# A change to a kernel

A Trainium2 kernel in Tile. Each change is traced through the code before it is run; then its result is given, and at the end why.

## The inputs

From the reference program:

~~~python
D_MODEL = 1024
BATCH = 1
SEQ = 1024
DEPTH = 1
CHUNK = 64
Q_BLOCK = 128
SB_WIDTH = D_MODEL // 2
SB_HEAD_DIM = 64
SB_HEADS = SB_WIDTH // SB_HEAD_DIM
ML_WIDTH = D_MODEL - SB_WIDTH
ML_HEADS = 4
ML_HEAD_DIM = ML_WIDTH // ML_HEADS
MIX_WIDTH = SB_WIDTH + ML_WIDTH
CONV_WIDTH = 4
IN_SIZES = (SB_WIDTH, SB_WIDTH, SB_WIDTH, 2 * ML_WIDTH, ML_WIDTH, ML_WIDTH, ML_HEADS, ML_HEADS)
IN_WIDTH = 3 * SB_WIDTH + 4 * ML_WIDTH + 2 * ML_HEADS
PEER_HEADS = 8
PEER_NKEYS = 128
PEER_EXPERTS = PEER_NKEYS * PEER_NKEYS
PEER_TOPK = 16
PEER_QDIM = 256
PEER_HALF = PEER_QDIM // 2
PEER_TOKEN_BLOCK = 128
N_MOD = 6
EPS = 1e-6
kernel_name = "hybrid_stickbreak_mlstm_peer_adaln"
_drawn_inputs = setup_inputs
def setup_inputs(seed: int = 0) -> dict:
    key = jax.random.key(seed)
    ks = jax.random.split(key, 20)
    nrm = jax.random.normal
    D = D_MODEL
    return {
        "x": nrm(ks[0], (BATCH, SEQ, D), jnp.float32),
        "c": nrm(ks[1], (BATCH, D), jnp.float32),
        "w_ada": nrm(ks[2], (DEPTH, D, N_MOD * D), jnp.float32) * (0.5 * D ** -0.5),
        "b_ada": nrm(ks[3], (DEPTH, N_MOD * D), jnp.float32) * 0.02,
        "g_norm1": 1.0 + 0.02 * nrm(ks[4], (DEPTH, D), jnp.float32),
        "w_in": nrm(ks[5], (DEPTH, D, IN_WIDTH), jnp.float32) * D ** -0.5,
        "b_igate": 0.1 * nrm(ks[6], (DEPTH, ML_HEADS), jnp.float32),
        "b_fgate": 3.0 + 3.0 * jax.random.uniform(ks[7], (DEPTH, ML_HEADS), jnp.float32),
        "conv_w": nrm(ks[8], (DEPTH, CONV_WIDTH, 2 * ML_WIDTH), jnp.float32) * CONV_WIDTH ** -0.5,
        "g_q_sb": 1.0 + 0.02 * nrm(ks[9], (DEPTH, SB_HEAD_DIM), jnp.float32),
        "g_k_sb": 1.0 + 0.02 * nrm(ks[10], (DEPTH, SB_HEAD_DIM), jnp.float32),
        "g_out_sb": 1.0 + 0.02 * nrm(ks[11], (DEPTH, SB_HEADS, SB_HEAD_DIM), jnp.float32),
        "g_out_ml": 1.0 + 0.02 * nrm(ks[12], (DEPTH, ML_HEADS, ML_HEAD_DIM), jnp.float32),
        "w_out": nrm(ks[13], (DEPTH, MIX_WIDTH, D), jnp.float32) * MIX_WIDTH ** -0.5,
        "g_norm2": 1.0 + 0.02 * nrm(ks[14], (DEPTH, D), jnp.float32),
        "w_q_peer": nrm(ks[15], (DEPTH, D, PEER_HEADS * PEER_QDIM), jnp.float32) * D ** -0.5,
        "sub_keys": nrm(ks[16], (DEPTH, PEER_HEADS, 2, PEER_NKEYS, PEER_HALF), jnp.float32) * PEER_HALF ** -0.5,
        "expert_u": nrm(ks[17], (DEPTH, PEER_EXPERTS, D), jnp.float32) * D ** -0.5,
        "expert_v": nrm(ks[18], (DEPTH, PEER_EXPERTS, D), jnp.float32),
    }
def setup_inputs(seed=0):
    import zlib
    import numpy as np
    out = dict(_drawn_inputs(seed))
    spreads = {}
    factors = {'g_norm1': 4.454,
     'b_igate': 200.0,
     'g_q_sb': 7.626,
     'g_k_sb': 7.393,
     'g_out_sb': 50.415,
     'g_out_ml': 81.545,
     'g_norm2': 15.128}
    for name, (base, spread) in spreads.items():
        noise = np.random.default_rng([zlib.crc32(name.encode()), seed]).standard_normal(out[name].shape)
        drawn = base * np.exp(spread * noise) if base else spread * noise
        out[name] = __import__('jax').numpy.asarray(drawn.astype(out[name].dtype))
    for name, factor in factors.items():
        out[name] = (out[name] * factor).astype(out[name].dtype)
    return out
~~~

## The kernel

This version passes the check below. Parts that the changes do not touch are left out, as marked.

~~~python
from contextlib import ExitStack
from itertools import islice
import concourse.bass as bass
import concourse.tile as tile
from concourse import mybir
from concourse.masks import make_identity
F32 = mybir.dt.float32
F32R = mybir.dt.float32r
BF16 = mybir.dt.bfloat16
I32 = mybir.dt.int32
U32 = mybir.dt.uint32
AF = mybir.ActivationFunctionType
ALU = mybir.AluOpType
AX = mybir.AxisListType
P = 128
S = 1024
D = 1024
KB = D // P
H = 512
NT = S // P
ND = 640
TG = ND // P
NG = NT - TG
GRP = [(0, 320), (320, 320)]
SETS = [(0, 5), (5, 3)]
CUTS = [[(0, 384), (384, 256)], [(0, 384)]]
UNITS = [(0, 3), (3, 2), (5, 3)]
CW = 384
TB = 32
BB = 4
ACT_HOT = (1, 3, 5, 7)
NB = 128
GB = 2
EPS = 1e-6
NEG = -1e30
NSEL = 128
CNT = [16, 8, 5, 4, 3, 2, 2, 2] + [1] * 8
START = [sum(CNT[:r]) for r in range(17)]
NCAND = START[16]
def weave(*parts):
    live = [[g, 0, n] for g, n in parts]
    while live:
        x = min(live, key=lambda x: (x[1] + 0.5) / x[2])
        x[1] += 1
        if next(x[0], live) is live:
            live.remove(x)
def chain(*gs):
    for g in gs:
        yield from g
def run(g):
    for _ in g:
        pass
class Kernel:
    def __init__(self, ctx, tc, a, outs, dbg=None):
        self.ctx, self.tc, self.nc, self.a, self.outs, self.dbg = ctx, tc, tc.nc, a, outs, dbg
    def split(self, src, hi, lo, hi_eng="s", lo_eng="v"):
        nc = self.nc
        if hi_eng == "s":
            nc.scalar.copy(hi, src)
        else:
            nc.vector.tensor_copy(hi, src)
        e = nc.vector if lo_eng == "v" else nc.gpsimd
        e.tensor_sub(lo, src, hi.bitcast(F32))
    def mm3(self, out, sh, sl, mh, ml, start, stop, skip=False):
        mm = self.nc.tensor.matmul
        mm(out, sh, mh, start=start, stop=False, skip_group_check=skip)
        mm(out, sh, ml, start=False, stop=False, skip_group_check=skip)
        mm(out, sl, mh, start=False, stop=stop, skip_group_check=skip)
    def dump(self, name, ap, sl=None):
        if self.dbg and name in self.dbg:
            dst = self.dbg[name]
            self.nc.sync.dma_start(dst if sl is None else dst[sl], ap)
    def consts(self):
        nc, a = self.nc, self.a
        c = self.cp = self.ctx.enter_context(self.tc.tile_pool(name="const", bufs=1))
        self.ident = c.tile([P, P], F32, name="ident")
        make_identity(nc, self.ident)
        ones = self.ones = c.tile([P, P], F32, name="ones")
        nc.gpsimd.memset(ones, 1.0)
        self.ones_r = c.tile([P, P], F32R, name="ones_r")
        nc.vector.tensor_copy(self.ones_r, ones)
        tmp = c.tile([P, P], F32, name="tmpc")
        nc.gpsimd.affine_select(out=tmp, in_=ones, pattern=[[-1, P]], base=0, channel_multiplier=1,
                                compare_op=ALU.is_ge, fill=0.0)
        self.tri_r = c.tile([P, P], F32R, name="tri_r")
        nc.vector.tensor_copy(self.tri_r, tmp)
        self.cot_r = c.tile([P, P], F32R, name="cot_r")
# ... lines 88 to 90 left out
        self.neg_strict = c.tile([P, P], F32, name="neg_strict")
        nc.gpsimd.affine_select(out=self.neg_strict, in_=zeros, pattern=[[1, P]], base=-1, channel_multiplier=-1,
                                compare_op=ALU.is_ge, fill=NEG)
        self.neg_causal = c.tile([P, P], F32, name="neg_causal")
        nc.gpsimd.affine_select(out=self.neg_causal, in_=zeros, pattern=[[1, P]], base=0, channel_multiplier=-1,
                                compare_op=ALU.is_ge, fill=NEG)
        self.mean64 = c.tile([P, P], F32, name="mean64")
# ... lines 98 to 100 left out
        self.mean128 = c.tile([P, P], F32, name="mean128")
        nc.gpsimd.memset(self.mean128, 1.0 / 128)
        self.eps = c.tile([P, 1], F32, name="eps")
        nc.gpsimd.memset(self.eps, EPS)
        small = {}
        for n, shape in (("g1c", [P, KB]), ("g2c", [P, KB]), ("b_ada_c", [P, 48]), ("gq", [P, 1]), ("gk", [P, 1]),
                         ("gsb", [P, 4]), ("gml", [P, 4]), ("convT", [P, KB, 4]), ("bif", [P, 1])):
            t = c.tile(shape, F32, name=n)
# ... lines 109 to 112 left out
        self.starts = c.tile([P, 16], F32, name="starts")
        for r in range(16):
            nc.gpsimd.memset(self.starts[:, r : r + 1], float(START[r]))
        self.iota = c.tile([P, P], F32, name="iota")
        nc.gpsimd.iota(self.iota, pattern=[[1, P]], base=0, channel_multiplier=0, allow_small_or_imprecise_dtypes=True)
        self.rows = c.tile([P, 2, 16, 16], BF16, name="rows")
        nc.vector.tensor_copy(self.rows[:, 0], self.starts.unsqueeze(2).to_broadcast([P, 16, 16]))
        nc.vector.tensor_copy(self.rows[:, 1], self.iota[:, 0:16].unsqueeze(2).to_broadcast([P, 16, 16]))
        self.iota_b = c.tile([P, P, 4], BF16, name="iota_b")
        nc.vector.tensor_copy(self.iota_b, self.iota.unsqueeze(2).to_broadcast([P, P, 4]))
        self.mean1024 = c.tile([P, P], F32, name="mean1024")
        nc.gpsimd.memset(self.mean1024, 1.0 / D)
        self.mod = c.tile([P, 48], F32, name="mod")
        self.mod_q = c.tile([P, 2, 48], F32, name="mod_q")
        self.scol = c.tile([P, KB], F32, name="scol")
        self.scol2 = c.tile([P, KB], F32, name="scol2")
    def mod_part(self, pool, lo, hi):
        nc, a = self.nc, self.a
        n = D // 2
        for m in range(lo, hi):
            for q in range(2):
                qs = slice(q * n, (q + 1) * n)
                w = pool.tile([P, n], F32, tag="ada", name=f"wada{m}_{q}", bufs=1)
# ... lines 136 to 142 left out
    def mod_rest(self, pool):
        nc = self.nc
        yield from self.mod_part(pool, 16, 48)
        nc.vector.scalar_tensor_tensor(out=self.scol2, in0=self.mod[:, 32:40], scalar=1.0, in1=self.g2c, op0=ALU.add,
                                       op1=ALU.mult)
        nc.sync.dma_start(self.g2_d.rearrange("(i p) -> p i", p=P), self.mod[:, 40:48])
    def sigmoid(self, out, x, t, mul=False):
        nc = self.nc
        nc.scalar.activation(t, x, AF.Abs)
        nc.scalar.activation(t, t, AF.Exp, scale=-1.0)
        nc.scalar.activation(t, t, AF.Ln, bias=1.0)
        nc.vector.scalar_tensor_tensor(out=t, in0=x, scalar=0.0, in1=t, op0=ALU.min, op1=ALU.subtract)
        if mul:
            nc.scalar.activation(t, t, AF.Exp)
            nc.vector.scalar_tensor_tensor(out=out, in0=t, scalar=float(mul), in1=x, op0=ALU.mult, op1=ALU.mult)
        else:
            nc.scalar.activation(out, t, AF.Exp)
    def rsqrt_wide(self, ms, tag, n=H, pool=None):
        nc, w = self.nc, pool or self.wk
        y = w.tile([P, H], F32, tag="rw_y", name=f"rwy{tag}", bufs=2)[:, :n]
        nc.scalar.activation(y, ms, AF.Ln, bias=self.eps[:, 0:1])
        nc.scalar.activation(y, y, AF.Exp, scale=-0.5)
        t = w.tile([P, H], F32, tag="rw_t", name=f"rwt{tag}", bufs=1)[:, :n]
        nc.scalar.activation(t, y, AF.Square)
        nc.vector.scalar_tensor_tensor(out=t, in0=ms, scalar=self.eps[:, 0:1], in1=t, op0=ALU.add, op1=ALU.mult)
        nc.vector.tensor_scalar(out=t, in0=t, scalar1=-0.5, scalar2=1.5, op0=ALU.mult, op1=ALU.add)
        nc.vector.tensor_mul(y, y, t)
        return y
    def weights(self, src, name):
        w = self.wp
        wh = w.tile([P, KB, 128], F32R, tag="wh", name=f"wh{name}", bufs=2)
        wl = w.tile([P, KB, 128], F32R, tag="wl", name=f"wl{name}", bufs=2)
        for q in range(4):
            ks = slice(2 * q, 2 * q + 2)
            wf = w.tile([P, 2, 128], F32, tag="wf", name=f"wf{name}_{q}", bufs=3)
            self.nc.sync.dma_start(wf, src[:, ks])
            self.split(wf, wh[:, ks], wl[:, ks], "s", "g")
        return wh, wl
    def start(self, hp, st):
        nc, a, pp = self.nc, self.a, self.pp
        xs = st.tile([P, KB, S], F32, tag="xs", name="xs")
        self.hh = hp.tile([P, KB, S], F32R, tag="hh", name="hh")
        self.hl = hp.tile([P, KB, S], F32R, tag="hl", name="hl")
        for f in range(2):
            fs = slice(f * H, f * H + H)
            ms = pp.tile([P, H], F32, tag="z", name=f"msx{f}")
            for k in range(KB):
                nc.sync.dma_start(xs[:, k, fs], a["xT"][:, k, fs])
                sq = st.tile([P, H], F32, tag="sq", name=f"sqx{f}_{k}", bufs=3)
# ... lines 192 to 194 left out
            for k in range(KB):
                if not f:
                    for m in (k, 8 + k):
                        w = st.tile([P, D], F32, tag="ada", name=f"wada{m}", bufs=4)
# ... lines 199 to 209 left out
                u = st.tile([P, H], F32, tag="u", name=f"u{f}_{k}", bufs=3)
                nc.vector.scalar_tensor_tensor(out=u, in0=xs[:, k, fs], scalar=self.scol[:, k : k + 1], in1=r,
                                               op0=ALU.mult, op1=ALU.mult)
                self.shifted(u, self.mod[:, k : k + 1], self.hh[:, k, fs], self.hl[:, k, fs])
    def shifted(self, u, shift, hi, lo):
        nc = self.nc
        nc.scalar.activation(hi, u, AF.Identity, bias=shift)
        nc.vector.scalar_tensor_tensor(out=lo, in0=u, scalar=shift, in1=hi.bitcast(F32), op0=ALU.add,
                                       op1=ALU.subtract)
    def feat(self, nb, name):
        wh, wl = self.weights(self.a["w_in"][nb], name)
        for f in range(2):
            fs = slice(f * H, f * H + H)
            ps = self.pp.tile([P, H], F32, tag="mm", name=f"ip{name}_{f}")
            for k in range(KB):
                self.mm3(ps, wh[:, k], wl[:, k], self.hh[:, k, fs], self.hl[:, k, fs], k == 0, k == KB - 1)
            yield f, ps
    def parts(self, tag, name):
        w = self.wk
        return [w.tile([P, ND], F32R, tag=tag + x, name=f"{tag}{x}{name}", bufs=2) for x in "hl"]
    def keep(self, src, f, parts, kv, q):
        nc = self.nc
        n = min(H, ND - f * H)
        es = slice(f * H, f * H + n)
        if kv is not None:
            nc.sync.dma_start(kv[:, 4 * f : 4 * f + 4, 0], src.rearrange("p (i n) -> p i n", n=P))
        elif f:
            nc.sync.dma_start(q, src[:, n:])
        self.split(src[:, :n], parts[0][:, es], parts[1][:, es], "s", "g")
    def proj_sb(self, p):
        nc, w, pp = self.nc, self.wk, self.pp
        kv = []
        for isk in (1, 0):
            qk = self.parts("qk"[isk], f"s{p}")
            for f, ps in self.feat(isk * 4 + p, f"{'qk'[isk]}{p}"):
                nm = f"{'qk'[isk]}{p}_{f}"
                sq = w.tile([P, H], F32, tag="sq", name=f"sq{nm}", bufs=1)
                nc.scalar.activation(sq, ps, AF.Square)
                q = w.tile([P, H], F32, tag="kst", name=f"n{nm}", bufs=4)
                nc.scalar.copy(q, ps)
                ms = pp.tile([P, H], F32, tag="mm", name=f"ms{nm}")
                nc.tensor.matmul(ms, self.mean64, sq, start=True, stop=True)
                r = self.rsqrt_wide(ms, nm)
                g = self.gk if isk else self.gq
                nc.vector.scalar_tensor_tensor(out=q, in0=q, scalar=g[:, 0:1], in1=r, op0=ALU.mult, op1=ALU.mult)
                self.keep(q, f, qk, self.kvs_d[p] if isk else None, self.qs_d[p])
                yield
            kv += qk
        v = self.parts("v", f"s{p}")
        yield from self.proj_v(8 + p, f"v{p}", v, self.kvs_d[p])
        self.kv["s", p] = kv + [x.rearrange("p (i n) -> p i n", n=P) for x in v]
    def proj_v(self, nb, name, v, dst):
        nc, w = self.nc, self.wk
        for f, ps in self.feat(nb, name):
            t = w.tile([P, H], F32, tag="kst", name=f"{name}_{f}", bufs=4)
            nc.scalar.copy(t, ps)
            tp = self.pp.tile([P, H], F32, tag="mm", name=f"t{name}_{f}")
# ... lines 267 to 269 left out
            t = w.tile([P, H], F32, tag="kst", name=f"d{name}_{f}", bufs=4)
# ... lines 271 to 276 left out
    def proj_ml(self, h):
        nc, w = self.nc, self.wk
        kv = []
        for isk in (1, 0):
            b = 4 * isk + h
            tail = None
            hi, lo = self.parts("qk"[isk], f"m{h}")
            kv += [hi, lo]
            for f, ps in self.feat(12 + b, f"c{b}"):
                fs = slice(f * H, f * H + H)
                cr = w.tile([P, H + 3], F32, tag="cr", name=f"craw{b}_{f}", bufs=2)
# ... lines 288 to 293 left out
                ca = w.tile([P, H], F32, tag="kst", name=f"cacc{b}_{f}", bufs=4)
# ... lines 295 to 298 left out
                t = w.tile([P, H], F32, tag="kst", name=f"csig{b}_{f}", bufs=4)
                self.sigmoid(ca, ca, t, 128.0 ** -0.5 if isk else 1.0)
                self.keep(ca, f, (hi, lo), self.kvm_d[h] if isk else None, self.qm_d[h])
                yield
        v = self.parts("v", f"m{h}")
        yield from self.proj_v(20 + h, f"vm{h}", v, self.kvm_d[h])
        self.kv["m", h] = kv + [x.rearrange("p (i n) -> p i n", n=P) for x in v]
    def proj_o(self, h):
        nc, w = self.nc, self.wk
        for f, ps in self.feat(24 + h, f"o{h}"):
            o = w.tile([P, H], F32, tag="kst", name=f"o{h}_{f}", bufs=4)
            t = w.tile([P, H], F32, tag="kst", name=f"osig{h}_{f}", bufs=4)
            nc.scalar.copy(o, ps)
            self.sigmoid(o, o, t)
            nc.sync.dma_start(self.o_d[h][:, f * H : f * H + H], o)
            yield
    def gates(self):
        nc, w, pp, c = self.nc, self.wk, self.pp, self.cp
        sel = w.tile([4, 4, P], F32, tag="sq", name="sel", bufs=1)
# ... lines 318 to 320 left out
        gi = w.tile([4, S], F32, tag="gi", name="gi", bufs=1)
        lf = w.tile([4, S], F32, tag="lf", name="lf", bufs=1)
        al = w.tile([4, S], F32, tag="al", name="al", bufs=1)
        m = w.tile([4, S], F32, tag="gm", name="gm", bufs=1)
        for fh, ps in self.feat(28, "g"):
            fs = slice(H * fh, H * fh + H)
            nc.scalar.activation(gi[:, fs], ps[0:4], AF.Identity, bias=self.bif[0:4, 0:1])
            f = w.tile([36, H], F32, tag="W", name=f"gf{fh}", bufs=2)
            nc.scalar.activation(f[32:36], ps[32:36], AF.Identity, bias=self.bif[32:36, 0:1])
            fa = w.tile([36, H], F32, tag="L", name=f"gfa{fh}", bufs=3)
# ... lines 331 to 346 left out
        ups = pp.tile([P, H], F32, tag="z", name="ups")
        for i in range(NT):
            nc.tensor.transpose(ups[:, 4 * i : 4 * i + 4], gi[:, i * P : (i + 1) * P], self.ident[0:4, 0:4])
        self.ucol = c.tile([P, NT, 4], F32, name="ucol")
        nc.vector.tensor_copy(self.ucol, ups[:, 0 : 4 * NT].rearrange("p (i h) -> p i h", h=4))
        tps = pp.tile([P, H], F32, tag="z", name="tps")
        ends = w.tile([4, NT], F32, tag="gend", name="gend", bufs=1)
# ... lines 354 to 356 left out
        tot = c.tile([P, NT, 4], F32, name="tot")
        nc.vector.tensor_copy(tot, tps[:, 0 : 4 * NT].rearrange("p (h i) -> p i h", i=NT))
        self.bias = {}
        for T in range(1, NT):
            B = c.tile([P, T, 4], F32, name=f"B{T}")
# ... lines 362 to 367 left out
    def stick_step(self, c, j, k, q, v):
        nc, w, pp = self.nc, self.ak, self.pp
        mm = nc.tensor.matmul
        t0, width, q0, C, Y, name = c
        nb = (t0 + width) // P
        nm = f"{name}_{j}"
# ... lines 374 to 376 left out
        z = [pp.tile([P, H], F32, tag="z", name=f"z{nm}_{e}")[:, :n] for e in range(2)]
        ts = slice(q0 + off, q0 + width)
        for i, (kx, qx) in enumerate(((k[0], q[0]), (k[0], q[1]), (k[1], q[0]))):
            for e in range(2):
                r = slice(64 * e, 64 * e + 64)
                mm(z[e], kx[r], qx[r, ts], start=i == 0, stop=i == 2)
        new = lambda t, b, dt=F32: w.tile([P, 2, 256], dt, tag=t, name=f"{t}{nm}", bufs=b)[:, :, :n]
        zs, L = new("zs", 3), new("L", 3)
        for e in range(2):
            if diag:
                nc.vector.tensor_add(zs[:, e, 0:P], z[e][:, 0:P], self.neg_strict)
            if n > P or not diag:
                fs = slice(P if diag else 0, n)
                (nc.vector.tensor_copy if e else nc.scalar.copy)(zs[:, e, fs], z[e][:, fs])
# ... lines 391 to 394 left out
        Lh, Ll = new("Lh", 2, F32R), new("Ll", 2, F32R)
        self.split(L, Lh, Ll, "v", "g")
        Cl = C[:, :, off:]
        mm(Cl, self.tri_r, Lh, start=first, stop=False, skip_group_check=True)
        mm(Cl, self.tri_r, Ll, start=False, stop=True, skip_group_check=True)
        W = new("W", 2)
        nc.vector.tensor_sub(W, zs, Cl)
        if not last:
            mm(Cl, self.cot_r, Lh, start=False, stop=False, skip_group_check=True)
            mm(Cl, self.cot_r, Ll, start=False, stop=True, skip_group_check=True)
        nc.scalar.activation(W, W, AF.Exp)
        Wh, Wl = new("Wh", 2, F32R), new("Wl", 2, F32R)
        self.split(W, Wh, Wl, "v", "g")
        self.mm3(Y[:, :, off:], v[0], v[1], Wh, Wl, first, last, True)
    def stick(self, p, u):
        nc, w, pp = self.nc, self.ak, self.pp
        s0, n0 = SETS[u][0] * P, SETS[u][1] * P
        y = w.tile([P, n0], F32, tag="yo", name=f"ysb{p}_{u}", bufs=1)
        def open_(t0, n):
            C, Y = [pp.tile([P, 2, 256], F32, tag=t, name=f"{t}{p}_{t0}")[:, :, :n] for t in "Cy"]
            return t0, n, 0 if u else t0, C, Y, f"{p}_{t0}"
        def close(c):
            t0, n, _, _, Y, _ = c
            for e in range(2):
                es = slice(64 * e, 64 * e + 64)
                nc.scalar.copy(y[es, t0 - s0 : t0 - s0 + n], Y[es, e])
        if u:
            q = self.load_q(self.qs_d[p], f"s{p}")
            kv = self.stream(self.kvs_d[p], f"s{p}")
            cs = [list(open_(896, 128)), list(open_(640, 256))]
            cs[0][2] = 256
            for j in range(7, -1, -1):
                k, v = kv(j)
                for c in cs:
                    if j * P < c[0] + c[1]:
                        self.stick_step(c, j, k, q, v)
                        yield
            for c in cs:
                close(c)
        else:
            kh, kl, qh, ql, vh, vl = self.kv["s", p]
            def run_(cs):
                for t0, n in cs:
                    c = open_(t0, n)
                    for j in range((t0 + n) // P - 1, -1, -1):
                        js = slice(j * P, (j + 1) * P)
                        self.stick_step(c, j, (kh[:, js], kl[:, js]), (qh, ql), (vh[:, j], vl[:, j]))
                        yield
                    close(c)
            live = [run_([(512, 128)]), run_([(256, 256), (0, 256)])]
            while live:
                for g in list(live):
                    if next(g, live) is live:
                        live.remove(g)
                    else:
                        yield
        for c0, n in CUTS[u]:
            cs = slice(c0, c0 + n)
            yf = y[:, cs]
            sq = w.tile([P, H], F32, tag="sq", name=f"sqy{p}_{u}_{c0}", bufs=1)[:, :n]
            nc.scalar.activation(sq, yf, AF.Square)
            ms = pp.tile([P, H], F32, tag="z", name=f"msy{p}_{u}_{c0}")[:, :n]
            nc.tensor.matmul(ms, self.mean64, sq, start=True, stop=True)
            r = self.rsqrt_wide(ms, f"y{p}_{u}_{c0}", n, w)
            nc.vector.scalar_tensor_tensor(out=yf, in0=yf, scalar=self.gsb[:, p : p + 1], in1=r, op0=ALU.mult,
                                           op1=ALU.mult)
            self.dump("ysb", yf, (slice(p * P, (p + 1) * P), slice(s0 + c0, s0 + c0 + n)))
            nc.sync.dma_start(self.mix_d[u][p][:, cs], yf)
            yield
    def load_q(self, src, nm):
        nc, w = self.nc, self.ak
        n = S - ND
        raw = w.tile([P, n], F32, tag="qraw", name=f"qraw{nm}", bufs=1)
        nc.sync.dma_start(raw, src)
        hi, lo = [w.tile([P, n], F32R, tag=f"q{x}", name=f"q{x}r{nm}", bufs=2) for x in "hl"]
        self.split(raw, hi, lo, "s", "g")
        return hi, lo
    def stream(self, src, nm):
        nc, w = self.nc, self.ak
        got = {}
        def get(j):
            if j // 2 not in got:
                i = j // 2
                raw = w.tile([P, 2, 2, P], F32, tag="kvr", name=f"kvr{nm}_{i}", bufs=2)
                nc.sync.dma_start(raw, src[:, 2 * i : 2 * i + 2])
                got[i] = [w.tile([P, 2, 2, P], F32R, tag=f"kv{x}", name=f"kv{x}{nm}_{i}", bufs=2) for x in "hl"]
                self.split(raw, got[i][0], got[i][1], "s", "g")
            hi, lo = got[j // 2]
            return [(hi[:, j % 2, x], lo[:, j % 2, x]) for x in range(2)]
        return get
    def mlstm(self, h, u):
        nc, w, pp = self.nc, self.ak, self.pp
        f = u == 2
        if f:
            qh, ql = self.load_q(self.qm_d[h], f"m{h}")
            kv = self.stream(self.kvm_d[h], f"m{h}")
        else:
            kh, kl, qh, ql, vh, vl = self.kv["m", h]
            kv = lambda j: [(x[:, j * P : (j + 1) * P] for x in (kh, kl)), (x[:, j] for x in (vh, vl))]
        t0, n = UNITS[u][0] * P, UNITS[u][1] * P
        q0 = 0 if f else t0
        fs = slice(t0, t0 + n)
        nb = (t0 + n) // P
        nmh = f"m{h}_{u}"
        dmb = w.tile([P, CW], F32, tag="dmb", name=f"dmb{nmh}", bufs=2)[:, :n]
        nc.sync.dma_start(dmb, self.dm_d[h, fs].partition_broadcast(P))
        acc = "yCy"[u]
        N = pp.tile([P, H], F32, tag=acc, name=f"num{nmh}")[:, :n]
        dn = pp.tile([P, H], F32, tag=acc, name=f"den{nmh}")[:, :n]
        for j in range(nb):
            off = max(0, j * P - t0)
            live = slice(off, n)
            (kjh, kjl), (vjh, vjl) = kv(j)
            nm = f"{nmh}_{j}"
            first, last = j == 0, j == nb - 1
            Sx = pp.tile([P, H], F32, tag="z", name=f"S{nm}")
            self.mm3(Sx[:, live], kjh, kjl, qh[:, q0 + off : q0 + n], ql[:, q0 + off : q0 + n], True, True)
            Dm = w.tile([P, H], F32, tag="zs", name=f"D{nm}", bufs=3)
            for T in range(max(j, t0 // P), nb):
                sl = slice(T * P - t0, (T + 1) * P - t0)
                if T == j:
                    nc.vector.tensor_add(Dm[:, sl], dmb[:, sl], self.neg_causal)
                    nc.scalar.activation(Dm[:, sl], Dm[:, sl], AF.Exp, bias=self.ucol[:, j, h : h + 1])
                else:
                    nc.scalar.activation(Dm[:, sl], dmb[:, sl], AF.Exp, bias=self.bias[T][:, j, h : h + 1])
            Pm = w.tile([P, H], F32, tag="L", name=f"P{nm}", bufs=3)
            nc.vector.tensor_mul(Pm[:, live], Sx[:, live], Dm[:, live])
            ph = w.tile([P, H], F32R, tag="Lh", name=f"Ph{nm}", bufs=2)
            pl = w.tile([P, H], F32R, tag="Ll", name=f"Pl{nm}", bufs=2)
            self.split(Pm[:, live], ph[:, live], pl[:, live], "v", "g")
            self.mm3(N[:, live], vjh, vjl, ph[:, live], pl[:, live], first, last)
            nc.tensor.matmul(dn[:, live], self.ones_r, ph[:, live], start=first, stop=False)
            nc.tensor.matmul(dn[:, live], self.ones_r, pl[:, live], start=False, stop=last)
            yield
        enm = w.tile([P, H], F32, tag="Wh", name=f"enm{nmh}", bufs=2)[:, :n]
        nc.sync.dma_start(enm, self.enm_d[h, fs].partition_broadcast(P))
        d = w.tile([P, H], F32, tag="W", name=f"d{nmh}", bufs=2)[:, :n]
        nc.scalar.activation(d, dn, AF.Abs)
        nc.vector.tensor_max(d, d, enm)
        nc.scalar.activation(d, d, AF.Ln)
        nc.scalar.activation(d, d, AF.Exp, scale=-1.0)
        y = w.tile([P, H], F32, tag="Wl", name=f"yml{nmh}", bufs=2)[:, :n]
        nc.vector.tensor_mul(y, N, d)
        sq = w.tile([P, H], F32, tag="sq", name=f"sqm{nmh}", bufs=1)[:, :n]
        nc.scalar.activation(sq, y, AF.Square)
        ms = pp.tile([P, H], F32, tag="z", name=f"ms{nmh}")[:, :n]
        nc.tensor.matmul(ms, self.mean128, sq, start=True, stop=True)
        r = self.rsqrt_wide(ms, nmh, n, w)
        nc.vector.scalar_tensor_tensor(out=y, in0=y, scalar=self.gml[:, h : h + 1], in1=r, op0=ALU.mult, op1=ALU.mult)
        o = w.tile([P, H], F32, tag="Wh", name=f"or{nmh}", bufs=2)[:, :n]
        nc.sync.dma_start(o, self.o_d[h][:, fs])
        nc.vector.tensor_mul(y, y, o)
        self.dump("yml", y, (slice(h * P, (h + 1) * P), fs))
        nc.sync.dma_start(self.mix_d[f][4 + h][:, t0 - f * ND : t0 - f * ND + n], y)
        yield
    def out_proj(self, f):
        nc, a, w, pp = self.nc, self.a, self.wk, self.pp
        t0, n = SETS[f][0] * P, SETS[f][1] * P
        cuts = [(slice(c, c + m), slice(t0 + c, t0 + c + m), m) for c, m in CUTS[f]]
        big = lambda nm: [(self.wb if f else self.dh).tile([P, KB, n], F32R, tag=f"big{x}", name=f"{nm}{x}{f}", bufs=1)
                          for x in "hl"]
        mh, ml = big("m")
        for k in range(KB):
            for lo, gl, m in cuts:
                v = w.tile([P, CW], F32, tag="kst", name=f"mx{f}_{k}_{m}", bufs=4)[:, :m]
                nc.sync.dma_start(v, self.mix_d[f][k][:, lo])
                self.split(v, mh[:, k, lo], ml[:, k, lo], "s", "g")
        yield
        acc = w.tile([P, ND], F32, tag="acc", name=f"acc{f}", bufs=1)
        for i in range(KB):
            wh, wl = self.weights(a["w_out"][i], f"wo{f}_{i}")
            for c, (lo, gl, m) in enumerate(cuts):
                ps = pp.tile([P, H], F32, tag="mm", name=f"op{f}_{i}_{c}")[:, :m]
                for k in range(KB):
                    self.mm3(ps, wh[:, k], wl[:, k], mh[:, k, lo], ml[:, k, lo], k == 0, k == KB - 1)
                x1 = w.tile([P, CW], F32, tag="kst", name=f"xr{f}_{i}_{c}", bufs=4)[:, :m]
                nc.sync.dma_start(x1, a["xT"][:, i, gl])
                nc.vector.scalar_tensor_tensor(out=x1, in0=ps, scalar=self.mod[:, 16 + i : 17 + i], in1=x1,
                                               op0=ALU.mult, op1=ALU.add)
                nc.sync.dma_start(self.x1_d[i][:, gl], x1)
                self.dump("x1T", x1, (slice(i * P, (i + 1) * P), gl))
                if i:
                    sq = w.tile([P, CW], F32, tag="sq", name=f"sqh{f}_{i}_{c}", bufs=2)[:, :m]
                    nc.scalar.activation(sq, x1, AF.Square)
                    nc.gpsimd.tensor_add(acc[:, lo], acc[:, lo], sq)
                else:
                    nc.scalar.activation(acc[:, lo], x1, AF.Square)
                if f:
                    self.to_tokens(i, x1, self.x1t_d)
            yield
        r = []
        for c, (lo, gl, m) in enumerate(cuts):
            ms = pp.tile([P, H], F32, tag="mm", name=f"msh{f}_{c}")[:, :m]
            nc.tensor.matmul(ms, self.mean1024, acc[:, lo], start=True, stop=True)
            r.append(self.rsqrt_wide(ms, f"h{f}_{c}", m))
        hh, hl = big("h2")
        if not f:
            self.dhh, self.dhl = hh, hl
        for k in range(KB):
            for c, (lo, gl, m) in enumerate(cuts):
                u = w.tile([P, CW], F32, tag="kst", name=f"h2{f}_{k}_{c}", bufs=4)[:, :m]
                nc.sync.dma_start(u, self.x1_d[k][:, gl])
                nc.vector.scalar_tensor_tensor(out=u, in0=u, scalar=self.scol2[:, k : k + 1], in1=r[c], op0=ALU.mult,
                                               op1=ALU.mult)
                sh = self.mod[:, 24 + k : 25 + k]
                self.shifted(u, sh, hh[:, k, lo], hl[:, k, lo])
                if f:
                    nc.vector.tensor_scalar(out=u, in0=u, scalar1=sh, scalar2=None, op0=ALU.add)
                    self.to_tokens(k, u, self.h2_d)
            yield
        self.h2 = hh, hl
    def to_tokens(self, i, src, dst):
        nc, w = self.nc, self.wk
        nm = f"{dst[0].name}_{i}"
        tp = self.pp.tile([P, H], F32, tag="y", name=f"tp{nm}")
        tk = w.tile([P, CW], F32, tag="rq", name=f"tk{nm}", bufs=2)
        for q in range(NG):
            nc.tensor.transpose(tp[:, q * P : (q + 1) * P], src[:, q * P : (q + 1) * P], self.ident)
        nc.scalar.copy(tk, tp[:, 0 : NG * P])
        for q in range(NG):
            nc.sync.dma_start(dst[q][:, i * P : (i + 1) * P], tk[:, q * P : (q + 1) * P])
    def route(self, f):
        nc, a, w, pp = self.nc, self.a, self.wk, self.pp
        hh, hl = self.h2
        nt = SETS[f][1]
        top = w.tile([P, nt, 16, 16], F32, tag="top", name=f"top{f}", bufs=1)
        tix = w.tile([P, nt, 16, 16], U32, tag="tix", name=f"tix{f}", bufs=1)
        for hp in range(16):
            wh, wl = self.weights(a["w_q"][hp], f"wq{f}_{hp}")
            sk = w.tile([P, P], F32, tag="sk", name=f"sk{f}_{hp}", bufs=2)
            nc.sync.dma_start(sk, a["skT"][:, hp])
            for c, (c0, m) in enumerate(CUTS[f]):
                nm = f"{f}_{hp}_{c}"
                lo = slice(c0, c0 + m)
                ps = pp.tile([P, H], F32, tag="mm", name=f"pq{nm}")[:, :m]
                for k in range(KB):
                    self.mm3(ps, wh[:, k], wl[:, k], hh[:, k, lo], hl[:, k, lo], k == 0, k == KB - 1)
                q = w.tile([P, CW], F32, tag="rq", name=f"rq{nm}", bufs=2)[:, :m]
                nc.scalar.copy(q, ps)
                sc = pp.tile([P, H], F32, tag="mm", name=f"sc{nm}")
                for i in range(m // P):
                    ts = slice(i * P, (i + 1) * P)
                    nc.tensor.matmul(sc[:, ts], q[:, ts], sk, start=True, stop=True)
                for i in range(m // P):
                    s = sc[:, i * P : (i + 1) * P]
                    t, ix = top[:, c0 // P + i, hp], tix[:, c0 // P + i, hp]
                    nc.vector.max(out=t[:, 0:8], in_=s)
                    nc.vector.max_index(ix[:, 0:8], t[:, 0:8], s)
                    mr = w.tile([P, P], F32, tag="mr", name=f"mr{nm}_{i}", bufs=2)
                    nc.vector.match_replace(out=mr, in_to_replace=t[:, 0:8], in_values=s, imm_value=NEG)
                    nc.vector.max(out=t[:, 8:16], in_=mr)
                    nc.vector.max_index(ix[:, 8:16], t[:, 8:16], mr)
            yield
            if hp % 2:
                self.level2(f, hp // 2, top, tix)
                yield
    def level2(self, f, h, top, tix):
# ... lines 652 to 654 left out
        nm = f"{f}_{h}"
        new = lambda t, *shape, dt=F32: w.tile([P, nt, *shape], dt, tag=t, name=f"{t}{nm}", bufs=1)
# ... lines 657 to 672 left out
        for i in range(nt):
            v.max(out=bs[:, i, 0:8], in_=cand[:, i])
            v.max_index(bp[:, i, 0:8], bs[:, i, 0:8], cand[:, i])
            mr = w.tile([P, NCAND], F32, tag="mr2", name=f"mr2_{nm}_{i}", bufs=2)
# ... lines 677 to 681 left out
        X = new("X", 16)
# ... lines 683 to 703 left out
        else:
            v.tensor_copy(self.i2[:, :, h], e2)
            v.tensor_scalar(out=self.i1[:, :, h], in0=e1, scalar1=1.0 / 64, scalar2=None, op0=ALU.mult)
        g = self.gate[:, SETS[f][0] : SETS[f][0] + nt, h]
        v.tensor_tensor(out=g, in0=bs, in1=bs[:, :, 0:1].to_broadcast([P, nt, 16]), op=ALU.subtract)
# ... lines 709 to 713 left out
    def lookup(self, pos, row, op, val, out, nm):
        nc, v, w = self.nc, self.nc.vector, self.wk
        bc = [P, pos.shape[1], 16, 16]
        hit = w.tile(bc, BF16, tag="hit", name=f"hit{nm}_{row}", bufs=1)
        v.tensor_tensor(out=hit, in0=pos.unsqueeze(2).to_broadcast(bc),
                        in1=self.rows[:, row].unsqueeze(1).to_broadcast(bc), op=op)
        big = w.tile(bc, F32, tag="big", name=f"big{nm}_{row}", bufs=1)
        nc.gpsimd.tensor_tensor(out=big, in0=hit, in1=val.unsqueeze(3).to_broadcast(bc), op=ALU.mult)
        v.tensor_reduce(out=out, in_=big.rearrange("p t q k -> p t k q"), axis=AX.X, op=ALU.add)
    def gather(self, T):
        nc, a, g = self.nc, self.a, self.gp
        h2 = g.tile([P, D], F32, tag="gh2", name=f"gh2_{T}", bufs=1)
        nc.sync.dma_start(h2, self.h2_d[T - TG])
        idx = self.idx[:, T - TG].rearrange("p h k -> p (h k)")
        A = g.tile([P, NSEL], F32, tag="gA", name=f"gA{T}", bufs=2)
        for k in range(NSEL):
            u = g.tile([P, D], F32, tag="gu", name=f"gu{T}_{k}", bufs=4)
            nc.gpsimd.indirect_dma_start(out=u, out_offset=None, in_=a["U"],
                                         in_offset=bass.IndirectOffsetOnAxis(ap=idx[:, k : k + 1], axis=0))
            nc.vector.scalar_tensor_tensor(out=u, in0=u, scalar=1.0, in1=h2, op0=ALU.mult, op1=ALU.mult,
# ... lines 734 to 737 left out
        y = g.tile([P, D], F32, tag="gy", name=f"gy{T}", bufs=1)
        nc.vector.memset(y, 0.0)
        for k in range(NSEL):
            vv = g.tile([P, D], F32, tag="gu", name=f"gv{T}_{k}", bufs=4)
            nc.gpsimd.indirect_dma_start(out=vv, out_offset=None, in_=a["V"],
                                         in_offset=bass.IndirectOffsetOnAxis(ap=idx[:, k : k + 1], axis=0))
            nc.vector.scalar_tensor_tensor(out=y, in0=vv, scalar=A[:, k : k + 1], in1=y, op0=ALU.mult, op1=ALU.add)
            yield
        x1 = g.tile([P, D], F32, tag="gu", name=f"gx1_{T}", bufs=4)
        nc.sync.dma_start(x1, self.x1t_d[T - TG])
        g2 = g.tile([P, D], F32, tag="gu", name=f"g2_{T}", bufs=4)
# ... lines 749 to 752 left out
    def gathers(self):
        for T in range(TG, NT):
            yield from self.gather(T)
    def wbuild(self, T):
        nc, wb, pp = self.nc, self.wb, self.pp
        srcs = [x[:, T].rearrange("p h k -> p (h k)") for x in (self.i1, self.i2, self.gate)]
        tp = pp.tile([P, H], F32, tag="y", name=f"wtp{T}")
        for i, src in enumerate(srcs):
            nc.tensor.transpose(tp[:, i * P : (i + 1) * P], src, self.ident)
        i1 = wb.tile([P, P], BF16, tag="wi1", name=f"wi1_{T}")
        nc.vector.tensor_copy(i1, tp[:, 0:P])
        i2g = wb.tile([P, 2, P], F32, tag="wi2", name=f"wi2_{T}")
        nc.vector.tensor_copy(i2g, tp[:, P : 3 * P].rearrange("p (a b) -> p a b", b=P))
        i2n = wb.tile([P, P], F32, tag="wi3", name=f"wi3_{T}")
        nc.vector.tensor_scalar(out=i2n, in0=i2g[:, 0], scalar1=-1.0, scalar2=None, op0=ALU.mult)
        for hf in range(P // TB):
            st = wb.tile([P, P, TB], F32, tag="wst", name=f"wst{T}_{hf}", bufs=2)
            for q in range(TB // 4):
                ts = slice(TB * hf + 4 * q, TB * hf + 4 * q + 4)
                nm = f"{T}_{hf}_{q}"
                o1 = wb.tile([P, P, 4], BF16, tag="wo1", name=f"wo1_{nm}", bufs=4)
                nc.vector.tensor_tensor(out=o1, in0=self.iota_b, in1=i1[:, ts].unsqueeze(1).to_broadcast([P, P, 4]),
                                        op=ALU.is_equal)
                o2 = wb.tile([P, 4, P], F32, tag="wo2", name=f"wo2_{nm}", bufs=4)
# ... lines 777 to 783 left out
                m = wb.tile([P, P, 4], F32, tag="wm", name=f"wm_{nm}", bufs=4)
                nc.gpsimd.tensor_tensor(out=m, in0=o1, in1=i2g[:, 1, ts].unsqueeze(1).to_broadcast([P, P, 4]),
                                        op=ALU.mult)
                ps = pp.tile([P, 4, P], F32, tag="y", name=f"wps{nm}")
# ... lines 788 to 792 left out
    def dense(self, dn):
        nc, a, pp = self.nc, self.a, self.pp
        hh, hl = self.dhh, self.dhl
        y = dn.tile([P, KB, ND], F32, tag="dy", name="dy", bufs=1)
        held = []
        for b in range(NB):
            uf = dn.tile([P, KB, P], F32, tag="uf", name=f"uf{b}", bufs=2)
            nc.sync.dma_start(uf, a["UT"][b])
            uh = dn.tile([P, KB, P], F32R, tag="uh", name=f"uh{b}", bufs=2)
            ul = dn.tile([P, KB, P], F32R, tag="ul", name=f"ul{b}", bufs=2)
            self.split(uf, uh, ul, "s", "g")
            vf = dn.tile([P, D], F32, tag="vf", name=f"vf{b}", bufs=1)
            nc.sync.dma_start(vf, a["V"][b * P : (b + 1) * P, :])
            vh = dn.tile([P, D], F32R, tag="vh", name=f"vh{b}", bufs=GB + 1)
            vl = dn.tile([P, D], F32R, tag="vl", name=f"vl{b}", bufs=GB + 1)
            self.split(vf, vh, vl, "s", "g")
            if b % BB == 0:
                wt = dn.tile([P, ND // TB, BB, TB], F32, tag="dw", name=f"dw{b}", bufs=2)
                nc.sync.dma_start(wt, self.w_d[:, :, b : b + BB].rearrange("g i b t -> i g b t"))
            g = dn.tile([P, ND], F32, tag="dg", name=f"dg{b}", bufs=3)
            for ci, (c0, n) in enumerate(GRP):
                cs = slice(c0, c0 + n)
                ps = pp.tile([P, H], F32, tag="zC"[ci], name=f"da{b}_{ci}")[:, :n]
                for k in range(KB):
                    self.mm3(ps, uh[:, k], ul[:, k], hh[:, k, cs], hl[:, k, cs], k == 0, k == KB - 1)
                nc.scalar.activation(g[:, cs], ps, AF.Gelu)
            g3 = g.rearrange("p (g t) -> p g t", t=TB)
            nc.vector.tensor_mul(g3, g3, wt[:, :, b % BB])
            gh = dn.tile([P, ND], F32R, tag="dgh", name=f"dgh{b}", bufs=GB + 1)
            gl = dn.tile([P, ND], F32R, tag="dgl", name=f"dgl{b}", bufs=GB + 1)
            self.split(g, gh, gl)
            held.append((vh, vl, gh, gl))
            yield
            if len(held) > GB or b == NB - 1:
                self.dense_out(y, held, b <= GB)
                held = held[GB:]
                yield
        for i in range(KB):
            x1 = dn.tile([P, ND], F32, tag="dg", name=f"dx1_{i}", bufs=3)
            nc.sync.dma_start(x1, self.x1_d[i][:, 0:ND])
            nc.vector.scalar_tensor_tensor(out=x1, in0=y[:, i], scalar=self.mod[:, 40 + i : 41 + i], in1=x1,
                                           op0=ALU.mult, op1=ALU.add)
            nc.sync.dma_start(self.outs[1][i * P : (i + 1) * P, :], x1)
    def dense_out(self, y, held, first):
        nc = self.nc
        for i in range(KB):
            ds = slice(i * P, (i + 1) * P)
            for ci, (c0, n) in enumerate(GRP):
                cs = slice(c0, c0 + n)
                ps = self.pp.tile([P, H], F32, tag="mm" if ci else "y", name=f"dy{i}_{ci}")[:, :n]
                for q, (vh, vl, gh, gl) in enumerate(held[:GB]):
                    self.mm3(ps, vh[:, ds], vl[:, ds], gh[:, cs], gl[:, cs], q == 0, q == GB - 1)
                if first:
                    nc.vector.tensor_copy(y[:, i, cs], ps)
                else:
                    nc.vector.tensor_add(y[:, i, cs], y[:, i, cs], ps)
    def build(self):
        tc, nc, ctx, a = self.tc, self.nc, self.ctx, self.a
        self.consts()
        pool = lambda n, b, **kw: ctx.enter_context(tc.tile_pool(name=n, bufs=b, **kw))
        dr = pool("dr", 1, space=bass.MemoryType.DRAM)
        tiles = lambda nm, n, shape: [dr.tile(shape, F32, name=f"{nm}{i}") for i in range(n)]
        self.o_d, self.mix_d = tiles("o_d", 4, [P, S]), [tiles(f"mix_d{f}_", KB, [P, n * P]) for f, (_, n) in enumerate(SETS)]
        self.kvs_d, self.kvm_d = tiles("kvs_d", 4, [P, NT, 2, P]), tiles("kvm_d", 4, [P, NT, 2, P])
        self.qs_d, self.qm_d = tiles("qs_d", 4, [P, S - ND]), tiles("qm_d", 4, [P, S - ND])
        self.x1_d = tiles("x1_d", KB, [P, S])
        self.x1t_d, self.h2_d = tiles("x1t_d", NG, [P, D]), tiles("h2_d", NG, [P, D])
        self.dm_d, self.enm_d = dr.tile([4, S], F32, name="dm_d"), dr.tile([4, S], F32, name="enm_d")
        self.g2_d = dr.tile([D], F32, name="g2_d")
        self.w_d = dr.tile([ND // TB, P, NB, TB], F32, name="w_d")
        self.pp = pool("ps", 2, space=bass.MemoryType.PSUM)
        self.kv = {}
        with ExitStack() as st:
            open_ = lambda n: st.enter_context(tc.tile_pool(name=n, bufs=1))
            self.sc_row = open_("mp").tile([P, D], F32, tag="sc_row", name="sc_row")
            nc.sync.dma_start(self.sc_row, a["c"].partition_broadcast(P))
            nc.scalar.activation(self.sc_row, self.sc_row, AF.Silu)
            tables = nc.scalar.preload_act_table_set("natural_log_exp_and_others")
            tc.keep_in_program_order(tables)
            self.wp, hp = open_("wp"), open_("hp")
            with tc.tile_pool(name="st", bufs=1) as self.wk:
                self.start(hp, self.wk)
            self.wk = self.ak = open_("wk")
            self.gates()
            run(self.proj_sb(0))
            rest = self.mod_rest(self.wk)
            for h in range(4):
                weave((self.proj_ml(h), 6), (self.stick(h, 0), 13))
                units = [(self.mlstm(h, 1), 6), (self.mlstm(h, 0), 4)]
                if h < 3:
                    weave((chain(self.proj_o(h), self.proj_sb(h + 1)), 8), *units, (islice(rest, 11), 11))
                else:
                    weave((self.proj_o(h), 2), *units, (rest, 1))
        self.dh, sel = pool("dh", 1), pool("selp", 1)
        self.i1 = sel.tile([P, TG, 8, 16], F32, tag="i1", name="i1")
        self.i2 = sel.tile([P, TG, 8, 16], F32, tag="i2", name="i2")
        self.idx = sel.tile([P, NG, 8, 16], I32, tag="idx", name="idx")
        self.gate = sel.tile([P, NT, 8, 16], F32, tag="gate", name="gate")
        with tc.tile_pool(name="wk3", bufs=1) as self.wk:
            self.wp = self.wk
            with tc.tile_pool(name="ak3", bufs=1) as self.ak:
                weave((chain(self.out_proj(0), self.route(0)), 41),
                      (chain(*(g for h in range(4) for g in (self.stick(h, 1), self.mlstm(h, 2)))), 4 * 25))
            with tc.tile_pool(name="wb", bufs=1) as self.wb:
                weave((chain(self.out_proj(1), self.route(1)), 41), (chain(*map(self.wbuild, range(TG))), 32 * TG))
        self.gp = pool("gp", 1)
        with tc.tile_pool(name="dn", bufs=1) as dn:
            weave((self.dense(dn), 2 * NB), (self.gathers(), NG * 256))
OUTS = [((S - ND, D), "float32"), ((D, ND), "float32")]
def assemble(got):
    import numpy as np
    return np.concatenate([got[1].T, got[0]]).reshape(1, S, D)
def layouts(inputs):
    import numpy as np
    g = {k: np.asarray(v) for k, v in inputs.items()}
    x = g["x"][0]
    def col(v):
        return np.ascontiguousarray(v.reshape(-1, P).T)
    def blocks(w):
        k, n = w.shape
        return np.ascontiguousarray(w.reshape(k // P, P, n // P, P).transpose(2, 1, 0, 3))
    w_in = g["w_in"][0]
    pad = np.zeros((D, P), np.float32)
    pad[:, 0:4] = w_in[:, 3584:3588]
    pad[:, 32:36] = w_in[:, 3588:3592]
    bif = np.zeros((P, 1), np.float32)
    bif[0:4, 0] = g["b_igate"][0]
    bif[32:36, 0] = g["b_fgate"][0]
    two = lambda v: np.ascontiguousarray(np.concatenate([v, v]).reshape(P, 1))
    return {
        "x": np.ascontiguousarray(x),
        "xT": np.ascontiguousarray(x.T.reshape(KB, P, S).transpose(1, 0, 2)),
        "c": np.ascontiguousarray(g["c"][0]),
        "w_adaT": np.ascontiguousarray(g["w_ada"][0].T.reshape(48, P, D)),
        "b_ada_c": col(g["b_ada"][0]),
        "g1c": col(g["g_norm1"][0]),
        "g2c": col(g["g_norm2"][0]),
        "w_in": np.concatenate([blocks(w_in[:, :3584]), blocks(pad)]),
        "bif": bif,
        "convT": np.ascontiguousarray(g["conv_w"][0].T.reshape(KB, P, 4).transpose(1, 0, 2)),
        "gq": two(g["g_q_sb"][0]),
        "gk": two(g["g_k_sb"][0]),
        "gsb": col(g["g_out_sb"][0].reshape(-1)),
        "gml": col(g["g_out_ml"][0].reshape(-1)),
        "w_out": blocks(g["w_out"][0]),
        "w_q": blocks(g["w_q_peer"][0]),
        "skT": np.ascontiguousarray(g["sub_keys"][0].reshape(16, P, P).transpose(2, 0, 1)),
        "UT": np.ascontiguousarray(g["expert_u"][0].reshape(NB, P, KB, P).transpose(0, 3, 2, 1)),
        "U": np.ascontiguousarray(g["expert_u"][0]),
        "V": np.ascontiguousarray(g["expert_v"][0]),
    }
def kernel(**inputs):
    import concourse.bacc as bacc
    from concourse.bass_utils import run_bass_kernel_spmd
    nc = bacc.Bacc("TRN2", target_bir_lowering=False, num_devices=1)
    arrays = {f"in_{k}_dram": v for k, v in layouts(inputs).items()}
    a = {k[3:-5]: nc.dram_tensor(k, v.shape, F32, kind="ExternalInput").ap() for k, v in arrays.items()}
    outs = [nc.dram_tensor(f"out_{i}_dram", shape, F32, kind="ExternalOutput").ap() for i, (shape, _) in enumerate(OUTS)]
    with tile.TileContext(nc, schedule_with_timeline_sim=True) as tc, ExitStack() as ctx:
        Kernel(ctx, tc, a, outs).build()
    r = run_bass_kernel_spmd(nc, [arrays], core_ids=[0])
    return assemble([r.results[0][f"out_{i}_dram"] for i in range(len(OUTS))])
~~~

## The check

Each version is built for the chip and then run in the instruction-level simulator with its race detector on. The run must end, and the outputs must be finite and agree with the reference within bounds. A version can fail by a data race, a semaphore race, a deadlock, NaN or inf, wrong values, a read of memory that it has not written, or a refusal by the build. The simulator fills memory that was never written with NaN and refuses most reads of bytes that still belong to an earlier tile. Tile gives a tile its slot at its first write; tiles of one tag take their slots in the order in which the code first writes them, while other ready work may be reordered; a deadlock over slots is found when the kernel is built. The race detector takes semaphore waits and drains, with what follows from them, as order. Queue order serves between TensorE's matmuls and transposes, except in the row-tile case below; on another engine it does not order a compute instruction's write after an earlier compute instruction's read, whatever the distance. It also counts as data races, when nothing orders them, two engines on one PSUM bank and 32-partition quadrant, reads included; two matmuls from different row tiles of one tiling mode into one bank and quadrant; and two Pool instructions in which different Q7 cores both read or both write the same 16 partitions, the cores being counted from each operand's start partition. A wait on an engine's compute instruction covers its earlier compute instructions. Most reads of SBUF or PSUM bytes last written under another tensor's name are refused, padding included.

## Change 1, to the kernel above

~~~diff
--- before.py
+++ after.py
@@ -464,7 +464,7 @@
     def load_q(self, src, nm):
         nc, w = self.nc, self.ak
         n = S - ND
-        raw = w.tile([P, n], F32, tag="qraw", name=f"qraw{nm}", bufs=1)
+        raw = w.tile([P, n], F32, tag="kst", name=f"qraw{nm}", bufs=4)
         nc.sync.dma_start(raw, src)
         hi, lo = [w.tile([P, n], F32R, tag=f"q{x}", name=f"q{x}r{nm}", bufs=2) for x in "hl"]
         self.split(raw, hi, lo, "s", "g")
@@ -475,9 +475,9 @@
         def get(j):
             if j // 2 not in got:
                 i = j // 2
-                raw = w.tile([P, 2, 2, P], F32, tag="kvr", name=f"kvr{nm}_{i}", bufs=2)
+                raw = w.tile([P, 2, 2, P], F32, tag="kst", name=f"kvr{nm}_{i}", bufs=4)
                 nc.sync.dma_start(raw, src[:, 2 * i : 2 * i + 2])
-                got[i] = [w.tile([P, 2, 2, P], F32R, tag=f"kv{x}", name=f"kv{x}{nm}_{i}", bufs=2) for x in "hl"]
+                got[i] = [w.tile([P, 2, 2, P], F32R, tag=f"k{x}", name=f"kv{x}{nm}_{i}", bufs=2) for x in "hl"]
                 self.split(raw, got[i][0], got[i][1], "s", "g")
             hi, lo = got[j // 2]
             return [(hi[:, j % 2, x], lo[:, j % 2, x]) for x in range(2)]
@@ -882,7 +882,7 @@
                 if h < 3:
                     weave((chain(self.proj_o(h), self.proj_sb(h + 1)), 8), *units, (islice(rest, 11), 11))
                 else:
-                    weave((self.proj_o(h), 2), *units, (rest, 1))
+                    weave((self.proj_o(h), 2), *units, (rest, 1), (self.stick(0, 1), 16))
         self.dh, sel = pool("dh", 1), pool("selp", 1)
         self.i1 = sel.tile([P, TG, 8, 16], F32, tag="i1", name="i1")
         self.i2 = sel.tile([P, TG, 8, 16], F32, tag="i2", name="i2")
@@ -892,7 +892,7 @@
             self.wp = self.wk
             with tc.tile_pool(name="ak3", bufs=1) as self.ak:
                 weave((chain(self.out_proj(0), self.route(0)), 41),
-                      (chain(*(g for h in range(4) for g in (self.stick(h, 1), self.mlstm(h, 2)))), 4 * 25))
+                      (chain(self.mlstm(0, 2), *(g for h in range(1, 4) for g in (self.stick(h, 1), self.mlstm(h, 2)))), 84))
             with tc.tile_pool(name="wb", bufs=1) as self.wb:
                 weave((chain(self.out_proj(1), self.route(1)), 41), (chain(*map(self.wbuild, range(TG))), 32 * TG))
         self.gp = pool("gp", 1)
~~~

### Trace

1. The diff, hunk by hunk.
 - `load_q`: `raw` moves from tag `qraw` (1 buffer) to `kst` (4 buffers), shape [128, 384], 1536 B per partition.
 - `stream`: `raw` moves from `kvr` (2) to `kst` (4), 2048 B; the hi/lo pairs move from `kvh`/`kvl` to `kh`/`kl` (2).
 - `build`, h = 3: the last weave gains `(self.stick(0, 1), 16)`; it now runs with `self.ak` = `wk`, using PSUM tags z, C, y and SBUF tags zs, L, Lh, Ll, W, Wh, Wl, yo, sq.
 - `build`, phase two: `stick(0, 1)` leaves the chain and the count becomes 84.

2. Counts. `cs` holds (896, 128) and (640, 256). With `if j * P < c[0] + c[1]`, j = 7 gives 896 < 1024 for the first and 896 < 896 false for the second, so one step. Each j = 6..0 gives two, so 15 steps; `CUTS[1]` adds one yield, 16 in all. Phase two: 100 - 16 = 84. Both constants agree.

3. Are the inputs of the early `stick(0, 1)` written? `self.kvs_d[0]` and `self.qs_d[0]` come from `proj_sb(0)`, run before the h loop; `keep` stores K for all eight blocks and the Q tail from column 640. The V store in `proj_v` lies partly in left-out lines, but its destination is the same `kvs_d[p]`. `mix_d[1][0]` is still written before `out_proj(1)` reads it. Data order holds.

4. Shapes and space. `parts` gives `kh`/`kl` slots of 640 × 4 = 2560 B, and the stream tile needs 2048 B. `qh`/`ql` slots of 2560 B take 1536 B. `kst` slots in `wk` are 2048 B. In `wk` the tags already exist. In `ak3`, `kst` costs 8192 B against 1536 + 4096 = 5632 B before, a growth of 2560 B; the total there cannot be formed from the printed lines.

5. PSUM. `self.pp` has bufs 2 with tags z, mm, C, y: eight banks, exactly the 8 × 2 KiB that the Trainium skill gives per partition. So C has two slots. Who wants C in the last weave? `mlstm(3, 1)` has `acc = "yCy"[1]` = C and takes two tiles, N and dn. `stick(0, 1)` takes two, one per entry of `cs`. Four tiles for two slots is harmless if one user finishes first.

6. Order from `weave`, key (x + 0.5)/n: stick 0.031, mlstm(3, 1) 0.083, mlstm(3, 0) 0.125, proj_o 0.25, rest 0.5. The first trips are therefore:
 - stick j = 7 on c0 (0.031): `mm(Cl, self.tri_r, Lh, ...)` first writes c0.C;
 - mlstm(3, 1) j = 0 (0.083): first writes N, then dn, both tag C;
 - stick j = 6 on c0 (0.094);
 - mlstm(3, 0) j = 0 (0.125): N and dn in tag y, where c0.Y already holds a slot;
 - stick j = 6 on c1 (0.156): first writes c1.C.
 First-write order in tag C is thus c0.C, N, dn, c1.C.

7. Can dn get a slot? c0.C and N hold both. N is last read by `nc.vector.tensor_mul(y, N, d)`, and d comes from `nc.scalar.activation(d, dn, AF.Abs)`, so N cannot be released before dn is written. The remaining way out is c0.C.

8. Can c0.C be released? Its last reader is `nc.vector.tensor_sub(W, zs, Cl)` of c0's step j = 0. Could c0 run ahead of c1 on its own? W has two buffers and is first written in code order: c0 j = 7, c0 j = 6, c1 j = 6, c0 j = 5, and so on. W of c0 j = 5 may not be written before W of c1 j = 6. That W reads c1's Cl, which needs c1.C, which stands behind dn in tag C. Hence dn waits for c0.C, c0.C for W of c0 j = 5 and later, that for W of c1 j = 6, that for c1.C, and that for dn. The cycle is closed.

9. Could reordering of ready work escape it? Other work may move, but not first writes within one tag, and both edges that matter are such orders. The left-out lines of `stick_step` lie before the printed C and W lines and do not alter this. Tag y repeats the trouble: c0.Y and the mlstm(3, 0) numerator fill both slots, its dn needs a third, and c1.Y comes after that.

10. Other places: `kh` keeps one slot for the K of `("m", 3)` until both mlstm units end, leaving one slot to cycle through four stream tiles; this alone would only be slow. `kst` tiles are short-lived.

11. Weighing: data, shapes and counts are sound, but the slot cycle over C (and y) arises on every schedule and stops the build before anything is simulated. The forecast is a deadlock over PSUM slots, found when the kernel is built.

Verdict before the run: it deadlocks (chance of passing: 4 in 100).

### Result

The version deadlocked.

~~~text
DeadlockException: Deadlock detected!
Tile kvhs0_2_5931 (needed by I-5933, InstTensorCopy from kernel.py::59) is waiting for a slot of tag 'kh' of pool 'wk' (bufs=2); all of that tag's slots are held by khm3_5083, kvhs0_3_5777.
Tile denm3_1_5818 (needed by I-5835, InstMatmult from kernel.py::526) is waiting for a slot of tag 'C' of pool 'ps' (bufs=2); all of that tag's slots are held by C0_896_5771, numm3_1_5817.
Tile osig3_1_6425 (needed by I-6427, InstActivation from kernel.py::151) is waiting for a slot of tag 'kst' of pool 'wk' (bufs=4); all of that tag's slots are held by kvrs0_0_6359, kvrs0_1_6180, kvrs0_2_5929, o3_1_6424.
Tile Lh0_640_6_5911 (needed by I-5913, InstTensorCopy from kernel.py::61) is waiting for a slot of tag 'Lh' of pool 'wk' (bufs=2); all of that tag's slots are held by Phm3_0_0_5886, Phm3_1_0_5828.
Tile denm3_0_5874 (needed by I-5893, InstMatmult from kernel.py::526) is waiting for a slot of tag 'y' of pool 'ps' (bufs=2); all of that tag's slots are held by numm3_0_5873, y0_896_5772.
If the tiles on a line above must be live at the same time, raise bufs= for their tag or give some of them another tag.
  line 951, in kernel: with tile.TileContext(nc, schedule_with_timeline_sim=True) as tc, ExitStack() as ctx:
~~~

## Trying a fix

Steps 6 to 9 already found it: `denm3_1` lacks a C slot beside `C0_896` and `numm3_1`; `denm3_0` lacks a y slot beside `numm3_0` and `y0_896`. The repair must keep `stick(0, 1)` behind both units in program order.

~~~diff
--- before.py
+++ after.py
@@ -883,5 +883,6 @@
                     weave((chain(self.proj_o(h), self.proj_sb(h + 1)), 8), *units, (islice(rest, 11), 11))
                 else:
-                    weave((self.proj_o(h), 2), *units, (rest, 1), (self.stick(0, 1), 16))
+                    weave((self.proj_o(h), 2), *units, (rest, 1))
+                    run(self.stick(0, 1))
         self.dh, sel = pool("dh", 1), pool("selp", 1)
         self.i1 = sel.tile([P, TG, 8, 16], F32, tag="i1", name="i1")
~~~

The units now free their C and y slots without needing anything from `stick(0, 1)`, and the two tiles it then takes per tag fit. Tag `kh` likewise: `khm3` is done before `kvhs0_2`, and each `kvr` tile in `kst` dies at its split. The stick still runs in phase one, so 84 stands. The remaining risk is SBUF space: `ak3` grows by 2560 B, and left-out lines hide the total. That seems likely to fit. Chance of passing: 87 in 100.

The patched version passed the check.

The passing run confirms the cycle and that the SBUF total, a forecast resting on left-out lines, fits; it was not run on a chip. The patch cures the fault and gives up only the code-order weaving of `stick(0, 1)` with the other parts of that weave. "must keep `stick(0, 1)` behind both units" is too strong: wholly ahead of them, it would free C and y too.

## Why change 1 failed

The rule comes from the given account of Tile: a slot is given at first write, in code order within a tag. So at a first write into a full tag, at least one tile that holds a slot must be able to reach its last use without that write, directly and through other waits. It is enough, though not needed, that at every such write one holder's last use stands earlier in the code. Before the change, one chain put all of `stick(0, 1)` ahead of `mlstm(0, 2)`, and no stick ran in the weave of `mlstm(3, 1)` and `mlstm(3, 0)`.

On a chip. The build stops while the instructions are being ordered, so no program exists and nothing reaches a chip.

The trace in hindsight. The forecast was right. Steps 5 to 8 decided it, and the recount agrees (16 yields, keys 0.031 to 0.156). Step 9's cycle over y is confirmed too; in the patched version both are gone.

Step 10's "`kst` tiles are short-lived" holds in code order only: in the stuck state kst's four slots are held by `kvrs0_0`, `kvrs0_1`, `kvrs0_2` and `o3_1`, the raw tile `kvrs0_2` being kept because its split waits for a kh slot. Step 8 closes the ring through W, where the message shows Lh as the waiting tag: `Lh0_640_6` waits on two tiles of the units, whose readers include matmuls into denominators without a slot. Both orders hold.

To carry over. When a generator is moved into a weave with others, list for each shared tag, PSUM accumulators above all, the first writes in weave order, and check that at no first write all slots of the tag are held by tiles whose last use needs that write, directly or through another wait.
